# A change to a kernel

A Trainium2 kernel in Tile. Each change is traced through the code before it is run; then its result is given, and at the end why.

## The inputs

From the reference program:

~~~python
D_MODEL = 1024
BATCH = 1
SEQ = 256
DEPTH = 1
RET_HEADS = 8
RET_DK = 64
RET_DV = 128
RET_CHUNK = 128
DIFF_HEADS = 8
DIFF_DK = 64
DIFF_DV = 2 * DIFF_DK
Q_BLOCK = 128
EPS = 1e-6
RET_QK = RET_HEADS * RET_DK
RET_V = RET_HEADS * RET_DV
DIFF_QK = DIFF_HEADS * 2 * DIFF_DK
DIFF_V = DIFF_HEADS * DIFF_DV
IN_SPLITS = (RET_QK, RET_QK, RET_V, RET_V, DIFF_QK, DIFF_QK, DIFF_V, DIFF_V, D_MODEL, D_MODEL)
N_IN = 2 * RET_QK + 2 * RET_V + 2 * DIFF_QK + 2 * DIFF_V + 2 * D_MODEL
DEPTH_2 = 2
N_A = DEPTH_2 // 2
N_B = DEPTH_2 - N_A
N_HEADS = 16
HEAD_DIM = D_MODEL // N_HEADS
D_FF = 2816
CONV_WIDTH = 31
RMS_EPS = 1e-6
LN_EPS = 1e-5
HALF_STEP = 0.5
_drawn_inputs = setup_inputs
def setup_inputs(seed=0):
    out = dict(first_inputs(seed))
    for name, value in second_inputs(seed + 1).items():
        if name != "x":
            out[name + "_2"] = value
    return out
def setup_inputs(seed=0):
    import zlib
    import numpy as np
    out = dict(_drawn_inputs(seed))
    spreads = {}
    factors = {'ret_norm_g': 8.0,
     'diff_q_norm_g': 8.0,
     'diff_k_norm_g': 8.0,
     'diff_lq1': 200.0,
     'diff_lk1': 46.352,
     'diff_lq2': 8.0,
     'diff_lk2': 8.0,
     'diff_sub_norm_g': 8.0,
     'ffn1_norm_2': 5.305,
     'mix_norm_2': 4.666,
     'ffn2_norm_2': 6.256,
     'conv_b_pw1_2': 32.222,
     'conv_b_dw_2': 22.959,
     'conv_ln_g_2': 19.764,
     'conv_ln_b_2': 39.9,
     'conv_b_pw2_2': 28.198,
     'kv_norm_2': 18.5,
     'final_norm_2': 25.778}
    for name, (base, spread) in spreads.items():
        noise = np.random.default_rng([zlib.crc32(name.encode()), seed]).standard_normal(out[name].shape)
        drawn = base * np.exp(spread * noise) if base else spread * noise
        out[name] = __import__('jax').numpy.asarray(drawn.astype(out[name].dtype))
    for name, factor in factors.items():
        out[name] = (out[name] * factor).astype(out[name].dtype)
    return out
~~~

## The kernel

This version passes the check below. Parts that the changes do not touch are left out, as marked.

~~~python
from contextlib import ExitStack
import numpy as np
import concourse.bass as bass
import concourse.tile as tile
from concourse import mybir
F32 = mybir.dt.float32
F32R = mybir.dt.float32r
AF = mybir.ActivationFunctionType
ALU = mybir.AluOpType
AX = mybir.AxisListType
P = 128
S = 256
D = 1024
KD = D // P
DFF = 2816
KF = DFF // P
FSPLIT = (0, 8, 15, 22)
TAPS = 31
PAD = TAPS - 1
EPS = 1e-6
LN_EPS = 1e-5
NEG = -1.0e30
LAM_INIT = 0.2
SLOT = KD * P
_PCOLS = [
# ... lines 26 to 29 left out
PCOL = {}
NPC = 0
for _n, _w in _PCOLS:
    PCOL[_n] = NPC
    NPC += _w
_CCOLS = [("ident", 128), ("dist", 384), ("tri", 128), ("smask", 384), ("decay", 8 * 256)]
CCOL = {}
NCC = 0
# ... lines 38 to 40 left out
class Weights:
    def __init__(self, nc, raw, hi, lo, order, ahead_dma, ahead_split):
        self.nc, self.raw, self.hi, self.lo = nc, raw, hi, lo
        self.order = order
        self.ad, self.asp = ahead_dma, ahead_split
        self.raws, self.pairs = [], []
        self.pos = 0
    def _dma(self, i):
        ap = self.order[i]
        n = ap.shape[1] * ap.shape[2]
        t = self.raw.tile([P, SLOT], F32, tag="wraw", name=f"wraw{i}")
        self.nc.sync.dma_start(out=t[:, :n], in_=ap.rearrange("p a b -> p (a b)"))
        self.raws.append(t)
    def _split(self, i):
        ap = self.order[i]
        n = ap.shape[1] * ap.shape[2]
        r = self.raws[i]
        h = self.hi.tile([P, SLOT], F32R, tag="whi", name=f"whi{i}")
        l = self.lo.tile([P, SLOT], F32R, tag="wlo", name=f"wlo{i}")
        self.nc.scalar.activation(h[:, :n], r[:, :n], AF.Copy)
        self.nc.vector.tensor_tensor(l[:, :n], r[:, :n], h.bitcast(F32)[:, :n], op=ALU.subtract)
        self.raws[i] = None
        sh = dict(a=ap.shape[1])
        self.pairs.append((
            h[:, :n].rearrange("p (a b) -> p a b", **sh), l[:, :n].rearrange("p (a b) -> p a b", **sh)
        ))
    def fill(self):
        last = len(self.order)
        while len(self.pairs) < min(self.pos + self.asp, last):
            while len(self.raws) < min(len(self.pairs) + self.ad, last):
                self._dma(len(self.raws))
            self._split(len(self.pairs))
        while len(self.raws) < min(len(self.pairs) + self.ad, last):
            self._dma(len(self.raws))
    def next(self):
        self.fill()
        w = self.pairs[self.pos]
        self.pairs[self.pos] = None
        self.pos += 1
        return w
class Rows:
    def __init__(self, gens=()):
        self.q = list(gens)
    def add(self, g):
        self.q.append(g)
    def tick(self):
        for g in list(self.q):
            try:
                next(g)
            except StopIteration:
                self.q.remove(g)
    def drain(self):
        while self.q:
            self.tick()
def block_kernel(tc, A, out, taps=None):
    nc = tc.nc
    taps = taps or {}
    es = ExitStack()
    with es:
        body(es, tc, nc, A, out, taps)
def body(es, tc, nc, A, out, taps):
    PSUM = bass.MemoryType.PSUM
    const = es.enter_context(tc.tile_pool(name="const", bufs=1))
    rawp = es.enter_context(tc.tile_pool(name="rawp", bufs=5))
    hip = es.enter_context(tc.tile_pool(name="hip", bufs=5))
    lop = es.enter_context(tc.tile_pool(name="lop", bufs=5))
    xp = es.enter_context(tc.tile_pool(name="xp", bufs=1))
    small = es.enter_context(tc.tile_pool(name="small", bufs=2))
    plin = es.enter_context(tc.tile_pool(name="plin", bufs=3, space=PSUM))
    psc = es.enter_context(tc.tile_pool(name="psc", bufs=2, space=PSUM))
    pat = es.enter_context(tc.tile_pool(name="pat", bufs=2, space=PSUM))
    psm = es.enter_context(tc.tile_pool(name="psm", bufs=1, space=PSUM))
    es.enter_context(tc.manual_schedule())
    def tap(name, t, shape):
        if name in taps:
            nc.sync.dma_start(out=taps[name], in_=t)
    w_in = A["w_in"]
    order = []
# ... lines 119 to 131 left out
    def ffn_order(nm, l):
        o = []
        for f in range(KF):
            o += [A[nm + "g"][l, f], A[nm + "u"][l, f]]
        for n in range(KD):
            o += [A[nm + "d"][l, n][:, a:b, :] for a, b in zip(FSPLIT, FSPLIT[1:])]
        return o
    order += ffn_order("f1", 0)
    for c in range(KD):
# ... lines 141 to 146 left out
    order += [A["w_v"][c] for c in range(4)]
    order += [A["w_q"][c] for c in range(4, 8)]
    order += [A["w_v"][c] for c in range(4, 8)]
    order += [A["w_ao"][c] for c in range(KD)]
    order += ffn_order("f2", 1)
    W = Weights(nc, rawp, hip, lop, order, 5, 4)
    h = [xp.tile([P, S], F32, name=f"h{k}") for k in range(KD)]
    prm = const.tile([P, NPC], F32, name="prm")
    W._dma(0)
    nc.scalar.dma_start(out=prm, in_=A["params"])
    for k in range(KD):
        (nc.scalar if k % 2 else nc.gpsimd).dma_start(out=h[k], in_=A["x"][:, k, :])
    cst = const.tile([P, 1024], F32, name="cst")
    nc.gpsimd.dma_start(out=cst, in_=A["consts"][:, 0:1024])
    def pc(name, j=0):
        c = PCOL[name] + j
        return prm[:, c:c + 1]
    def cc(name):
        o, n = CCOL[name]
        return cst[:, o:o + n]
    ident = cc("ident")
    ones = const.tile([P, P], F32, name="ones")
    nc.vector.memset(ones, 1.0)
    epst = const.tile([P, 2], F32, name="epst")
    nc.vector.memset(epst[:, 0:1], EPS)
    nc.vector.memset(epst[:, 1:2], LN_EPS)
    half = const.tile([P, 2], F32, name="half")
    nc.vector.memset(half, 0.0)
    nc.vector.memset(half[0:64, 0:1], 1.0)
    nc.vector.memset(half[64:128, 1:2], 1.0)
    ident_r = const.tile([P, P], F32R, name="ident_r")
    nc.scalar.activation(ident_r, ident, AF.Copy)
    def mm(o, l, r, start, stop, **kw):
        nc.tensor.matmul(o, l, r, start=start, stop=stop, **kw)
    def mm3(o, wh, wl, xh, xl, start, stop, **kw):
        mm(o, wh, xh, start, False, **kw)
        mm(o, wh, xl, False, False, **kw)
        mm(o, wl, xh, False, stop, **kw)
    def split(dst_hi, dst_lo, src):
        nc.scalar.activation(dst_hi, src, AF.Copy)
        nc.vector.tensor_tensor(dst_lo, src, dst_hi.bitcast(F32), op=ALU.subtract)
    xpool = {"x": xp}
    def newx(tag):
        xp = xpool[tag]
        return (
            [xp.tile([P, S], F32R, tag=f"{tag}h{k}", name=f"{tag}h{k}") for k in range(KD)],
            [xp.tile([P, S], F32R, tag=f"{tag}l{k}", name=f"{tag}l{k}") for k in range(KD)],
        )
    class Norm:
        def __init__(self, targets, stats=True):
            self.targets = targets
            self.x = [newx(t) for t, _, _ in targets]
            self.stats = stats
            self.acc = None
        def chunk(self, k):
            for (tag, gn, gj), (xh, xl) in zip(self.targets, self.x):
                g = pc(gn, gj + k)
                nc.scalar.activation(xh[k], h[k], AF.Copy, scale=g)
                nc.vector.scalar_tensor_tensor(
                    out=xl[k], in0=h[k], scalar=g, in1=xh[k].bitcast(F32),
                    op0=ALU.mult, op1=ALU.subtract)
            if not self.stats:
                return
            if k == 0:
                self.acc = small.tile([P, S], F32, tag="nacc", name="nacc")
                nc.gpsimd.tensor_tensor(self.acc, h[k], h[k], op=ALU.mult)
            elif k < KD - 1:
                sq = small.tile([P, S], F32, tag="nsq", name="nsq")
                nc.gpsimd.tensor_tensor(sq, h[k], h[k], op=ALU.mult)
                nc.gpsimd.tensor_tensor(self.acc, self.acc, sq, op=ALU.add)
            else:
                self.sq = small.tile([P, S], F32, tag="nsq7", name="nsq7")
                nc.scalar.activation(self.sq, h[k], AF.Square)
        def finish(self):
            ss = psm.tile([P, 512], F32, tag="sm", name="ss")
            for t in range(2):
                for j, src in enumerate((self.acc, self.sq)):
                    mm(ss[:, t:t + 1], src[:, t * P:(t + 1) * P], ones[:, 0:1], j == 0, j == 1)
            r = small.tile([P, 2], F32, tag="rtok", name="rtok")
            nc.scalar.activation(r, ss[:, 0:2], AF.Sqrt, scale=1.0 / D, bias=epst[:, 0:1])
            self.rtok = small.tile([P, 2], F32, tag="rtok2", name="rtok2")
            nc.vector.reciprocal(self.rtok, r)
            rb = psm.tile([P, 512], F32, tag="sm", name="rb")
            for t in range(2):
                mm(rb[:, t * P:(t + 1) * P], self.rtok[:, t:t + 1].to_broadcast([P, P]), ident, True, True)
            self.R = small.tile([P, S], F32, tag="R", name="R")
            nc.scalar.activation(self.R, rb[:, 0:S], AF.Copy)
            self.R2 = self.R[:, None, :].to_broadcast([P, 2, S])
    bg = Rows()
    def lin1(ps, xh, xl, kn=KD):
        wh, wl = W.next()
        for k in range(kn):
            mm3(ps, wh[:, k, :], wl[:, k, :], xh[k], xl[k], k == 0, k == kn - 1)
        bg.tick()
    def lin2(ps, xh, xl, late=False, mid=None):
        if late:
            ws = [W.next(), W.next()]
            for c in range(2):
                wh, wl = ws[c]
                for k in range(KD - 1):
                    mm3(ps[:, c * S:(c + 1) * S], wh[:, k, :], wl[:, k, :], xh[k], xl[k],
                        c == 0 and k == 0, False)
            if mid is not None:
                mid()
            k = KD - 1
            for c in range(2):
                wh, wl = ws[c]
                mm3(ps[:, c * S:(c + 1) * S], wh[:, k, :], wl[:, k, :], xh[k], xl[k], False, c == 1)
            bg.tick()
            bg.tick()
        else:
            for c in range(2):
                wh, wl = W.next()
                for k in range(KD):
                    mm3(ps[:, c * S:(c + 1) * S], wh[:, k, :], wl[:, k, :], xh[k], xl[k],
                        c == 0 and k == 0, c == 1 and k == KD - 1)
                bg.tick()
    def lint():
        return plin.tile([P, 512], F32, tag="lin", name="lin")
    def two(ps):
        return ps.rearrange("p (a b) -> p a b", a=2)
    def linv(xh, xl, half_i, dst, rtok, tiles):
        ps = [lint(), lint()]
        for kq in range(tiles):
            wh, wl = W.next()
            for j in range(2):
                k = kq * 2 + j
                for t in range(2):
                    ts = slice(t * P, (t + 1) * P)
                    mm3(ps[t], xh[k][:, ts], xl[k][:, ts], wh[:, j, :], wl[:, j, :],
                        k == 0, k == KD - 1)
            bg.tick()
        for t in range(2):
            nc.scalar.activation(dst[:, t, half_i * 512:(half_i + 1) * 512], ps[t], AF.Copy,
                                 scale=rtok[:, t:t + 1])
    def rsqrt_rows(ss_ps, G, scale, pool):
        r = pool.tile([P, 2 * G], F32, tag="rr", name="rr")
        nc.scalar.activation(r, ss_ps[:, 0:2 * G], AF.Sqrt, scale=scale, bias=epst[:, 0:1])
        r2 = pool.tile([P, 2 * G], F32, tag="rr2", name="rr2")
        nc.vector.reciprocal(r2, r)
        tp = psm.tile([P, 512], F32, tag="sm", name="tp")
        for t in range(2):
            nc.tensor.transpose(tp[0:G, t * P:(t + 1) * P], r2[:, t * G:(t + 1) * G], ident)
        rh = pool.tile([G, S], F32R, tag=f"rh{G}", name="rh")
        rl = pool.tile([G, S], F32R, tag=f"rl{G}", name="rl")
        nc.scalar.activation(rh, tp[0:G, 0:S], AF.Copy)
        nc.vector.tensor_tensor(rl, tp[0:G, 0:S], rh.bitcast(F32), op=ALU.subtract)
        return rh, rl
    b1 = ExitStack()
    s8 = b1.enter_context(tc.tile_pool(name="s8", bufs=8))
    at1 = b1.enter_context(tc.tile_pool(name="at1", bufs=1))
    at2 = b1.enter_context(tc.tile_pool(name="at2", bufs=2))
    def big(name, dt=F32):
        return s8.tile([P, KD, S], dt, tag="s8", name=name)
    decay = at1.tile([P, 8, 256], F32, name="decay")
    nc.gpsimd.dma_start(out=decay, in_=A["consts"][:, 1024:].rearrange("p (a b) -> p a b", a=8))
    dist_r = at1.tile([P, 384], F32R, name="dist_r")
    nc.scalar.activation(dist_r, cc("dist"), AF.Copy)
    idh = at1.tile([P, 8, P], F32R, name="idh")
    for hd in range(8):
        nc.scalar.activation(idh[:, hd, :], ident, AF.Copy, scale=2.0 ** -(hd + 1))
    sel32 = s8.tile([32, 32, 64], F32R, tag="s8", name="sel32")
    nc.scalar.activation(sel32, ident[0:32, 0:32][:, :, None].to_broadcast([32, 32, 64]), AF.Copy)
    lam = at1.tile([P, 4], F32, name="lam")
    prod = at1.tile([P, 2], F32, name="prod")
    nc.vector.tensor_tensor(prod[:, 0:1], pc("lq1"), pc("lk1"), op=ALU.mult)
    nc.vector.tensor_tensor(prod[:, 1:2], pc("lq2"), pc("lk2"), op=ALU.mult)
    lps = psm.tile([P, 512], F32, tag="sm", name="lps")
    mm(lps[:, 0:2], ones, prod, True, True)
    nc.scalar.activation(lam[:, 0:2], lps[:, 0:2], AF.Exp)
    nc.vector.tensor_tensor(lam[:, 2:3], lam[:, 1:2], lam[:, 0:1], op=ALU.subtract)
    nc.vector.tensor_scalar(lam[:, 3:4], lam[:, 2:3], LAM_INIT, None, op0=ALU.subtract)
    qg = at1.tile([P, 1], F32, name="qg")
    nc.vector.tensor_scalar(qg, pc("q_g"), 0.125, None, op0=ALU.mult)
    subg = at1.tile([P, 8], F32, name="subg")
    sg0 = PCOL["sub_g"]
    nc.vector.tensor_scalar(subg, prm[:, sg0:sg0 + 8], 1.0 - LAM_INIT, None, op0=ALU.mult)
    n0 = Norm([("x", "norm_g", 0)])
    for k in range(KD):
        n0.chunk(k)
    xh, xl = n0.x[0]
    qd, kd = big("qd"), big("kd")
    ssd = pat.tile([P, 512], F32, tag="at", name="ssd")
    first = True
    for side, dst in enumerate((qd, kd)):
        for c in range(0, 8, 2):
            ps = lint()
            if first:
                lin2(ps, xh, xl, late=True, mid=n0.finish)
                first = False
            else:
                lin2(ps, xh, xl)
            nc.vector.tensor_tensor(dst[:, c:c + 2, :], two(ps), n0.R2, op=ALU.mult)
            for j in range(2):
                sq = at2.tile([P, S], F32, tag="sq", name="sq")
                nc.gpsimd.tensor_tensor(sq, dst[:, c + j, :], dst[:, c + j, :], op=ALU.mult)
                def stat(sq=sq, g=side * 16 + 2 * (c + j)):
                    yield
                    yield
                    for t in range(2):
                        mm(ssd[:, t * 32 + g:t * 32 + g + 2], sq[:, t * P:(t + 1) * P], half, True, True)
                bg.add(stat())
    vd = big("vd").rearrange("p (t a) s -> p t (a s)", t=2)
    od = big("od")
    ctx = {}
    def qk_norm():
        yield
        yield
        yield
        ctx["rows"] = rsqrt_rows(ssd, 32, 1.0 / 64, at1)
        yield
    def dhead(hd):
        rh, rl = ctx["rows"]
        bc = pat.tile([P, 512], F32, tag="at", name="bc")
        for side in range(2):
            g0 = side * 16 + 2 * hd
            sel = sel32[:, g0:g0 + 2, :].rearrange("p a b -> p (a b)")
            for j, m in enumerate((rh, rl)):
                mm(bc[:, side * S:(side + 1) * S], sel, m, side == 0 and j == 0, side == 1 and j == 1)
        for side, (dst, g) in enumerate(((qd, qg[:, 0:1]), (kd, pc("k_g")))):
            nc.vector.scalar_tensor_tensor(
                out=dst[:, hd, :], in0=dst[:, hd, :], scalar=g, in1=bc[:, side * S:(side + 1) * S],
                op0=ALU.mult, op1=ALU.mult)
        yield
        sc = [psc.tile([P, 512], F32, tag="sc", name="sc") for _ in range(2)]
        for j in range(2):
            pr = slice(64 * j, 64 * j + 64)
            mm(sc[j][:, 0:384], idh[:, hd, :], dist_r, True, False)
            mm(sc[j][:, 0:256], qd[pr, hd, P:S], kd[pr, hd, :], False, False)
            mm(sc[j][:, 256:384], qd[pr, hd, 0:P], kd[pr, hd, 0:P], False, True)
        yield
        pt = at2.tile([P, 2, 384], F32, tag="pt", name="pt")
        st = at2.tile([P, 16], F32, tag="st", name="st")
        for j in range(2):
            for t in range(2):
                cs = slice(0, 256) if t == 0 else slice(256, 384)
                i = 2 * j + t
                nc.vector.tensor_reduce(st[:, i:i + 1], sc[j][:, cs], axis=AX.X, op=ALU.max, negate=True)
                nc.scalar.activation(pt[:, j, cs], sc[j][:, cs], AF.Exp, bias=st[:, i:i + 1],
                                     accum_out=st[:, 4 + i:5 + i])
        yield
        nc.vector.reciprocal(st[:, 8:12], st[:, 4:8])
        nc.vector.tensor_scalar(st[:, 12:14], st[:, 10:12], lam[:, 3:4], None, op0=ALU.mult)
        at = at2.tile([P, 384], F32, tag="a", name="a")
        for t in range(2):
            cs = slice(0, 256) if t == 0 else slice(256, 384)
            nc.vector.tensor_scalar(at[:, cs], pt[:, 0, cs], st[:, 8 + t:9 + t], None, op0=ALU.mult)
            nc.vector.scalar_tensor_tensor(
                out=at[:, cs], in0=pt[:, 1, cs], scalar=st[:, 12 + t:13 + t], in1=at[:, cs],
                op0=ALU.mult, op1=ALU.add)
        yield
        tp = pat.tile([P, 512], F32, tag="at", name="tp")
        nc.tensor.transpose(tp[:, 0:128], at[:, 256:384], ident)
        nc.tensor.transpose(tp[:, 128:256], at[:, 0:128], ident)
        nc.tensor.transpose(tp[:, 256:384], at[:, 128:256], ident)
        aT = at2.tile([P, 384], F32, tag="aT", name="aT")
        nc.scalar.activation(aT, tp[:, 0:384], AF.Copy)
        yield
        pv = pat.tile([P, 512], F32, tag="at", name="pv")
        es_ = slice(hd * P, (hd + 1) * P)
        mm(pv[:, 0:256], vd[:, 0, es_], aT[:, 0:256], True, False)
        mm(pv[:, 128:256], vd[:, 1, es_], aT[:, 256:384], False, True)
        nc.scalar.activation(od[:, hd, :], pv[:, 0:256], AF.Copy)
        yield
    def dgroup():
        yield from qk_norm()
        for hd in range(8):
            live.append(dhead(hd))
            yield
            yield
        ctx["d_started"] = True
    live = []
    def run_live():
        while True:
            for g in list(live):
                try:
                    next(g)
                except StopIteration:
                    live.remove(g)
            if not live and ctx.get("d_started"):
                return
            yield
    bg.add(run_live())
    bg.add(dgroup())
    for hf in range(2):
        linv(xh, xl, hf, vd, n0.rtok, 4)
    qr, kr = at1.tile([P, 4, S], F32, name="qr"), at1.tile([P, 4, S], F32, name="kr")
    for dst in (qr, kr):
        for c in range(0, 4, 2):
            ps = lint()
            lin2(ps, xh, xl)
            nc.vector.tensor_tensor(dst[:, c:c + 2, :], two(ps), n0.R2, op=ALU.mult)
    vr = big("vr").rearrange("p (t a) s -> p t (a s)", t=2)
    for hf in range(2):
        linv(xh, xl, hf, vr, n0.rtok, 4)
    bg.drain()
    orr = big("orr")
    def rhead(hd):
        pr = slice(64 * (hd % 2), 64 * (hd % 2) + 64)
        c = hd // 2
        sc = psc.tile([P, 512], F32, tag="sc", name="sc")
        mm(sc[:, 0:256], kr[pr, c, 0:P], qr[pr, c, :], True, False)
        mm(sc[:, 256:384], kr[pr, c, P:S], qr[pr, c, P:S], False, True)
        yield
        wt = at2.tile([P, 384], F32, tag="a", name="wt")
        nc.vector.tensor_tensor(wt[:, 0:256], sc[:, 0:256], decay[:, hd, :], op=ALU.mult)
        nc.vector.tensor_tensor(wt[:, 256:384], sc[:, 256:384], decay[:, hd, 0:P], op=ALU.mult)
        yield
        pv = pat.tile([P, 512], F32, tag="at", name="pv")
        es_ = slice(hd * P, (hd + 1) * P)
        mm(pv[:, 0:256], vr[:, 0, es_], wt[:, 0:256], True, False)
        mm(pv[:, 128:256], vr[:, 1, es_], wt[:, 256:384], False, True)
        nc.scalar.activation(orr[:, hd, :], pv[:, 0:256], AF.Copy)
        yield
    def head_stats(src, ss):
        for hd in range(8):
            sq = at2.tile([P, S], F32, tag="sq", name="sq")
            nc.gpsimd.tensor_tensor(sq, src[:, hd, :], src[:, hd, :], op=ALU.mult)
            yield
            for t in range(2):
                mm(ss[:, t * 8 + hd:t * 8 + hd + 1], sq[:, t * P:(t + 1) * P], ones[:, 0:1], True, True)
    def gated(src, gate, gcol, rows, dh, dl):
        rh, rl = rows
        for hd in range(8):
            bc = pat.tile([P, 512], F32, tag="at", name="bc")
            sel = ident_r[0:8, hd:hd + 1].to_broadcast([8, P])
            mm(bc[:, 0:S], sel, rh, True, False)
            mm(bc[:, 0:S], sel, rl, False, True)
            nc.vector.scalar_tensor_tensor(out=src[:, hd, :], in0=src[:, hd, :], scalar=gcol(hd), in1=bc[:, 0:S],
                                           op0=ALU.mult, op1=ALU.mult)
            nc.gpsimd.tensor_tensor(src[:, hd, :], src[:, hd, :], gate[:, hd, :], op=ALU.mult)
            yield
            split(dh[:, hd, :], dl[:, hd, :], src[:, hd, :])
    def gates(dst, func):
        for c in range(0, 8, 2):
            ps = lint()
            lin2(ps, xh, xl)
            t = at2.tile([P, 2, S], F32, tag="pt", name="gt")
            nc.vector.tensor_tensor(t, two(ps), n0.R2, op=ALU.mult)
            nc.scalar.activation(dst[:, c:c + 2, :], t, func)
    gd = big("gd")
    ssd2 = pat.tile([P, 512], F32, tag="at", name="ssd2")
    def d_stats():
        yield from head_stats(od, ssd2)
        yield
        ctx["drows"] = rsqrt_rows(ssd2, 8, 1.0 / 128, at1)
    def r_all():
        for hd in range(8):
            yield from rhead(hd)
    bg.add(d_stats())
    gates(gd, AF.Silu)
    bg.drain()
    odh, odl = big("odh", F32R), big("odl", F32R)
    bg.add(gated(od, gd, lambda hd: subg[:, hd:hd + 1], ctx["drows"], odh, odl))
    bg.add(r_all())
    gr = big("gr")
    gates(gr, AF.Silu)
    mgr = big("mgr")
    gates(mgr, AF.Sigmoid)
    bg.drain()
    ssr = pat.tile([P, 512], F32, tag="at", name="ssr")
    def r_stats():
        yield from head_stats(orr, ssr)
        yield
        ctx["rrows"] = rsqrt_rows(ssr, 8, 1.0 / 128, at1)
    bg.add(r_stats())
    mgd = big("mgd")
    gates(mgd, AF.Sigmoid)
    bg.drain()
    orh, orl = big("orh", F32R), big("orl", F32R)
    bg.add(gated(orr, gr, lambda hd: pc("ret_g", hd), ctx["rrows"], orh, orl))
    m = mgd
    odhs, odls = [odh[:, k, :] for k in range(8)], [odl[:, k, :] for k in range(8)]
    for c in range(0, 8, 2):
        ps = lint()
        lin2(ps, odhs, odls)
        nc.vector.tensor_tensor(m[:, c:c + 2, :], two(ps), mgd[:, c:c + 2, :], op=ALU.mult)
    bg.drain()
    orhs, orls = [orh[:, k, :] for k in range(8)], [orl[:, k, :] for k in range(8)]
    mh, ml = big("mh", F32R), big("ml", F32R)
    for c in range(0, 8, 2):
        ps = lint()
        lin2(ps, orhs, orls)
        t = at2.tile([P, 2, S], F32, tag="pt", name="gt")
        nc.vector.tensor_tensor(t, two(ps), mgr[:, c:c + 2, :], op=ALU.mult)
        nc.vector.tensor_tensor(t, t, m[:, c:c + 2, :], op=ALU.add)
        split(mh[:, c:c + 2, :], ml[:, c:c + 2, :], t)
    mhs, mls = [mh[:, k, :] for k in range(8)], [ml[:, k, :] for k in range(8)]
    n1 = Norm([("x", "f1n", 0)])
    for c in range(0, 8, 2):
        ps = lint()
        lin2(ps, mhs, mls, late=(c == 0))
        for j in range(2):
            nc.vector.tensor_tensor(h[c + j], ps[:, j * S:(j + 1) * S], h[c + j], op=ALU.add)
            n1.chunk(c + j)
    for k in range(KD):
        tap(f"b1_{k}", h[k], None)
    b1.close()
    def ffn(norm, nxt):
        xh, xl = norm.x[0]
        with tc.tile_pool(name="mid", bufs=1) as midp, tc.tile_pool(name="ftmp", bufs=3) as ft:
            mh, ml = [], []
            for f in range(KF):
                ps = lint()
                lin2(ps, xh, xl, late=(f == 0), mid=norm.finish if f == 0 and norm.stats else None)
                t = ft.tile([P, 2, S], F32, tag="t", name="t")
                nc.vector.tensor_tensor(t, two(ps), norm.R2, op=ALU.mult)
                sg = ft.tile([P, S], F32, tag="sg", name="sg")
                nc.scalar.activation(sg, t[:, 0, :], AF.Silu)
                mf = ft.tile([P, S], F32, tag="mf", name="mf")
                nc.vector.tensor_tensor(mf, sg, t[:, 1, :], op=ALU.mult)
                a = midp.tile([P, S], F32R, name=f"mh{f}")
                b = midp.tile([P, S], F32R, name=f"ml{f}")
                split(a, b, mf)
                mh.append(a)
                ml.append(b)
            for n in range(KD):
                ps = lint()
                for f0, f1 in zip(FSPLIT, FSPLIT[1:]):
                    wh, wl = W.next()
                    for f in range(f0, f1):
                        k = f - f0
                        mm3(ps[:, 0:S], wh[:, k, :], wl[:, k, :], mh[f], ml[f], f == 0, f == KF - 1)
                nc.vector.scalar_tensor_tensor(out=h[n], in0=ps[:, 0:S], scalar=0.5, in1=h[n],
                                               op0=ALU.mult, op1=ALU.add)
                nxt(n)
    def conv(norm, nxt):
        xh, xl = norm.x[0]
        with tc.tile_pool(name="cv", bufs=1) as cv, tc.tile_pool(name="ct", bufs=3) as ct:
            glu = [cv.tile([P, PAD + S], F32, name=f"glu{c}") for c in range(KD)]
            y = [cv.tile([P, S], F32, name=f"y{c}") for c in range(KD)]
# ... lines 578 to 580 left out
            def tap_w(c, j):
                o = w0 + c * TAPS + j
                return prm[:, o:o + 1]
            mean = psc.tile([P, 512], F32, tag="sc", name="mean")
            om = cv.tile([P, P], F32, name="om")
            nc.vector.memset(om, 1.0 / D)
            def conv_chunk(c):
                nc.vector.tensor_scalar(y[c], glu[c][:, 0:S], tap_w(c, 0), pc("b_dw", c),
                                        op0=ALU.mult, op1=ALU.add)
                for j in range(1, TAPS):
                    nc.vector.scalar_tensor_tensor(out=y[c], in0=glu[c][:, j:j + S], scalar=tap_w(c, j), in1=y[c],
                                                   op0=ALU.mult, op1=ALU.add)
                    if j % 4 == 3:
                        yield
                mm(mean[:, 0:S], om, y[c], c == 0, c == KD - 1)
            def conv_all():
                for c in range(KD):
                    while c >= ctx["glu"]:
                        yield
                    yield from conv_chunk(c)
            ctx["glu"] = 0
            bg.add(conv_all())
            for c in range(KD):
                ps = lint()
                lin2(ps, xh, xl, late=(c == 0), mid=norm.finish if c == 0 else None)
                t = ct.tile([P, 2, S], F32, tag="t", name="t")
                nc.vector.tensor_tensor(t, two(ps), norm.R2, op=ALU.mult)
                sg = ct.tile([P, S], F32, tag="sg", name="sg")
# ... lines 609 to 613 left out
            mn = ct.tile([P, S], F32, tag="mn", name="mn")
            nc.scalar.activation(mn, mean[:, 0:S], AF.Copy)
            var = psc.tile([P, 512], F32, tag="sc", name="var")
            for c in range(KD):
                nc.vector.tensor_tensor(y[c], y[c], mn, op=ALU.subtract)
                sq = ct.tile([P, S], F32, tag="sq", name="sq")
                nc.scalar.activation(sq, y[c], AF.Square)
                for t in range(2):
                    mm(var[:, t:t + 1], sq[:, t * P:(t + 1) * P], ones[:, 0:1],
                       c == 0 and t == 0, c == KD - 1 and t == 1)
            r = ct.tile([P, 4], F32, tag="lr", name="lr")
            nc.scalar.activation(r[:, 0:2], var[:, 0:2], AF.Sqrt, scale=1.0 / D, bias=epst[:, 1:2])
            nc.vector.reciprocal(r[:, 2:4], r[:, 0:2])
            rb = psm.tile([P, 512], F32, tag="sm", name="rb")
            for t in range(2):
                mm(rb[:, t * P:(t + 1) * P], r[:, 2 + t:3 + t].to_broadcast([P, P]), ident, True, True)
            zh, zl = newx("x")
            for c in range(KD):
                nc.vector.tensor_tensor(y[c], y[c], rb[:, 0:S], op=ALU.mult)
                z = ct.tile([P, S], F32, tag="z", name="z")
                nc.scalar.activation(z, y[c], AF.Silu, scale=pc("ln_g", c), bias=pc("ln_b", c))
                split(zh[c], zl[c], z)
            for c in range(0, KD, 2):
                ps = lint()
                lin2(ps, zh, zl, late=(c == 0))
                for j in range(2):
                    n = c + j
                    nc.vector.scalar_tensor_tensor(out=h[n], in0=ps[:, j * S:(j + 1) * S], scalar=pc("b_pw2", n),
                                                   in1=h[n], op0=ALU.add, op1=ALU.add)
                    nxt(n)
    xpool["y"] = es.enter_context(tc.tile_pool(name="yp", bufs=1))
    n2 = Norm([("x", "mixn", 0)])
    ffn(n1, n2.chunk)
    for k in range(KD):
        tap(f"f1_{k}", h[k], None)
    n3 = Norm([("y", "f2n", 0)])
    conv(n2, n3.chunk)
    for k in range(KD):
        tap(f"cv_{k}", h[k], None)
    n4 = Norm([("x", "f1n", 8), ("y", "kvn", 0)])
    ffn(n3, n4.chunk)
    for k in range(KD):
        tap(f"f2_{k}", h[k], None)
    kvp = es.enter_context(tc.tile_pool(name="kvp", bufs=1))
    kt = kvp.tile([P, KD, S], F32, name="kt")
    kvh, kvl = n4.x[1]
    for c in range(0, KD, 2):
        ps = lint()
        lin2(ps, kvh, kvl, late=(c == 0), mid=n4.finish if c == 0 else None)
        nc.vector.tensor_tensor(kt[:, c:c + 2, :], two(ps), n4.R2, op=ALU.mult)
    kv_rtok = kvp.tile([P, 2], F32, name="kv_rtok")
    nc.vector.tensor_copy(kv_rtok, n4.rtok)
    n4.stats = False
    n5 = Norm([("x", "mixn", 8)])
    ffn(n4, n5.chunk)
    for k in range(KD):
        tap(f"l1f1_{k}", h[k], None)
    with tc.tile_pool(name="sa", bufs=1) as sa, tc.tile_pool(name="sb", bufs=2) as sb:
        qt = sa.tile([P, KD, S], F32, name="qt")
        vt = sa.tile([P, 2, D], F32, name="vt")
        ntri = sa.tile([P, P], F32, name="ntri")
        nc.vector.tensor_scalar(ntri, cc("tri"), -1.0, None, op0=ALU.mult)
        nones = sa.tile([P, P], F32, name="nones")
        nc.vector.memset(nones, -1.0)
        smask = sa.tile([P, 384], F32R, name="smask")
        nc.scalar.activation(smask, cc("smask"), AF.Copy)
        xpool["o"] = sa
        oh, ol = newx("o")
        wts = {}
        def shead(hd):
            pr = slice(64 * (hd % 2), 64 * (hd % 2) + 64)
            c = hd // 2
            z = psc.tile([P, 512], F32, tag="sc", name="z")
            mm(z[:, 0:384], ident_r, smask, True, False)
            mm(z[:, 0:256], kt[pr, c, 0:P], qt[pr, c, :], False, False)
            mm(z[:, 256:384], kt[pr, c, P:S], qt[pr, c, P:S], False, True)
            yield
            e = sb.tile([P, 384], F32, tag="e", name="e")
            nc.scalar.activation(e, z[:, 0:384], AF.Abs)
            nc.scalar.activation(e, e, AF.Exp, scale=-1.0)
            nc.scalar.activation(e, e, AF.Ln, bias=1.0)
            sp = sb.tile([P, 384], F32, tag="sp", name="sp")
            nc.vector.scalar_tensor_tensor(out=sp, in0=z[:, 0:384], scalar=0.0, in1=e, op0=ALU.max, op1=ALU.add)
            yield
            kw = dict(skip_group_check=True)
            mm(z[:, 0:256], ntri, sp[:, 0:256], False, False, **kw)
            mm(z[:, 128:256], nones, sp[:, 256:384], False, False, **kw)
            mm(z[:, 256:384], ntri, sp[:, 256:384], False, True, **kw)
            yield
            wt = sa.tile([P, 384], F32, tag="wt", bufs=10, name="wt")
            nc.scalar.activation(wt, z[:, 0:384], AF.Exp)
            wts[hd] = wt
        pvs = {}
        def spv(c):
            pv = pat.tile([P, 512], F32, tag="at", name="pv")
            for j in range(2):
                hd = 2 * c + j
                ds_ = slice(hd * 64, hd * 64 + 64)
                pr = slice(64 * j, 64 * j + 64)
                wt = wts.pop(hd)
                mm(pv[pr, 0:256], vt[:, 0, ds_], wt[:, 0:256], True, False)
                mm(pv[pr, 128:256], vt[:, 1, ds_], wt[:, 256:384], False, True)
            of = sb.tile([P, S], F32, tag="of", name="of")
            nc.vector.tensor_copy(of, pv[:, 0:256])
            split(oh[c], ol[c], of)
        def heads(cs):
            for c in cs:
                while c >= ctx["q"]:
                    yield
                a, b = shead(2 * c), shead(2 * c + 1)
                for _ in range(4):
                    for g in (a, b):
                        try:
                            next(g)
                        except StopIteration:
                            pass
                    yield
        def pvgen(cs, hf):
            for c in cs:
                while ctx["v"] <= hf or 2 * c + 1 not in wts:
                    yield
                yield
                spv(c)
                yield
# ... lines 738 to 766 left out
    with tc.tile_pool(name="fin", bufs=2) as fin:
        for k in range(KD):
            o = fin.tile([P, S], F32, tag="o", bufs=4, name="o")
# ... lines 770 to 774 left out
    def put(name, a):
        o, n = CCOL[name]
        c[:, o:o + n] = a.reshape(P, n)
# ... lines 778 to 780 left out
    dist = P + p - k
    dist = np.where(dist >= 0, -dist.astype(np.float64), -(2.0 ** 110))
# ... lines 783 to 785 left out
    sm = np.where(p < q, 0.0, NEG)
# ... lines 787 to 790 left out
    for hd in range(8):
# ... lines 792 to 795 left out
def _lay(w):
    k, n = w.shape[-2:]
    lead = w.shape[:-2]
    w = w.reshape(*lead, k // P, P, n // P, P)
    return np.moveaxis(w, [-4, -3, -2, -1], [-2, -3, -4, -1])
def _lay_v(w):
    return w.reshape(4, 2, P, 2, 512).transpose(3, 0, 2, 1, 4).reshape(8, P, 2, 512)
def _lay_down(w):
    return w.reshape(2, KF, P, KD, P).transpose(0, 3, 2, 1, 4)
def _cols(v):
    return np.asarray(v).reshape(-1, P).T
def layout(inp):
    g = {k: np.asarray(v) for k, v in inp.items()}
    A = {}
# ... lines 810 to 827 left out
    prm = np.zeros((P, NPC), np.float32)
    def put(name, a):
        prm[:a.shape[0], PCOL[name]:PCOL[name] + a.shape[1]] = a
# ... lines 831 to 833 left out
    for nm, src in (("q_g", "diff_q_norm_g"), ("k_g", "diff_k_norm_g")):
# ... lines 835 to 851 left out
def kernel(**inputs):
# ... lines 853 to 856 left out
    for name, a in layout(inputs).items():
        arrays[f"in_{name}_dram"] = a
        args[name] = nc.dram_tensor(f"in_{name}_dram", a.shape, mybir.dt.from_np(a.dtype), kind="ExternalInput").ap()
    out = nc.dram_tensor("out_0_dram", (P, KD, S), F32, kind="ExternalOutput").ap()
# ... lines 861 to 865 left out
~~~

## The check

Each version is built for the chip and then run in the instruction-level simulator with its race detector on. The run must end, and the outputs must be finite and agree with the reference within bounds. A version can fail by a data race, a semaphore race, a deadlock, NaN or inf, wrong values, a read of memory that it has not written, or a refusal by the build. The simulator fills memory that was never written with NaN and refuses most reads of bytes that still belong to an earlier tile. Tile gives a tile its slot at its first write; tiles of one tag take their slots in the order in which the code first writes them, while other ready work may be reordered; a deadlock over slots is found when the kernel is built.

## Change 1, to the kernel above

~~~diff
--- before.py
+++ after.py
@@ -72,6 +72,10 @@
             self._split(len(self.pairs))
         while len(self.raws) < min(len(self.pairs) + self.ad, last):
             self._dma(len(self.raws))
+    def fill1(self):
+        while len(self.raws) < 3:
+            self._dma(len(self.raws))
+        self._split(0)
     def next(self):
         self.fill()
         w = self.pairs[self.pos]
@@ -150,12 +154,13 @@
     order += [A["w_ao"][c] for c in range(KD)]
     order += ffn_order("f2", 1)
     W = Weights(nc, rawp, hip, lop, order, 5, 4)
-    h = [xp.tile([P, S], F32, name=f"h{k}") for k in range(KD)]
+    h_all = xp.tile([P, KD, S], F32, name="h_all")
+    h = [h_all[:, k, :] for k in range(KD)]
     prm = const.tile([P, NPC], F32, name="prm")
+    nc.scalar.dma_start(out=prm, in_=A["params"])
+    nc.sync.dma_start(out=h_all[:, 0:2, :], in_=A["x"][:, 0:2, :])
     W._dma(0)
-    nc.scalar.dma_start(out=prm, in_=A["params"])
-    for k in range(KD):
-        (nc.scalar if k % 2 else nc.gpsimd).dma_start(out=h[k], in_=A["x"][:, k, :])
+    nc.sync.dma_start(out=h_all[:, 2:8, :], in_=A["x"][:, 2:8, :])
     cst = const.tile([P, 1024], F32, name="cst")
     nc.gpsimd.dma_start(out=cst, in_=A["consts"][:, 0:1024])
     def pc(name, j=0):
@@ -170,12 +175,14 @@
     epst = const.tile([P, 2], F32, name="epst")
     nc.vector.memset(epst[:, 0:1], EPS)
     nc.vector.memset(epst[:, 1:2], LN_EPS)
-    half = const.tile([P, 2], F32, name="half")
-    nc.vector.memset(half, 0.0)
-    nc.vector.memset(half[0:64, 0:1], 1.0)
-    nc.vector.memset(half[64:128, 1:2], 1.0)
+    zsel = const.tile([P, 64], F32, name="zsel")
+    nc.gpsimd.memset(zsel, 0.0)
+    nc.gpsimd.memset(zsel[0:64, 31:32], 1.0)
+    nc.gpsimd.memset(zsel[64:128, 32:33], 1.0)
+    zone = const.tile([P, 16], F32, name="zone")
+    nc.gpsimd.memset(zone, 0.0)
+    nc.gpsimd.memset(zone[:, 7:8], 1.0)
     ident_r = const.tile([P, P], F32R, name="ident_r")
-    nc.scalar.activation(ident_r, ident, AF.Copy)
     def mm(o, l, r, start, stop, **kw):
         nc.tensor.matmul(o, l, r, start=start, stop=stop, **kw)
     def mm3(o, wh, wl, xh, xl, start, stop, **kw):
@@ -218,20 +225,19 @@
                 self.sq = small.tile([P, S], F32, tag="nsq7", name="nsq7")
                 nc.scalar.activation(self.sq, h[k], AF.Square)
         def finish(self):
+            nc.vector.tensor_tensor(self.acc, self.acc, self.sq, op=ALU.add)
             ss = psm.tile([P, 512], F32, tag="sm", name="ss")
+            mm(ss[:, 0:S], ones, self.acc, True, True)
+            self.R = small.tile([P, S], F32, tag="R", name="R")
+            nc.scalar.activation(self.R, ss[:, 0:S], AF.Sqrt, scale=1.0 / D, bias=epst[:, 0:1])
+            nc.vector.reciprocal(self.R, self.R)
+            self.R2 = self.R[:, None, :].to_broadcast([P, 2, S])
+        def tokens(self):
+            rt = pat.tile([P, 512], F32, tag="at", name="rt")
             for t in range(2):
-                for j, src in enumerate((self.acc, self.sq)):
-                    mm(ss[:, t:t + 1], src[:, t * P:(t + 1) * P], ones[:, 0:1], j == 0, j == 1)
-            r = small.tile([P, 2], F32, tag="rtok", name="rtok")
-            nc.scalar.activation(r, ss[:, 0:2], AF.Sqrt, scale=1.0 / D, bias=epst[:, 0:1])
-            self.rtok = small.tile([P, 2], F32, tag="rtok2", name="rtok2")
-            nc.vector.reciprocal(self.rtok, r)
-            rb = psm.tile([P, 512], F32, tag="sm", name="rb")
-            for t in range(2):
-                mm(rb[:, t * P:(t + 1) * P], self.rtok[:, t:t + 1].to_broadcast([P, P]), ident, True, True)
-            self.R = small.tile([P, S], F32, tag="R", name="R")
-            nc.scalar.activation(self.R, rb[:, 0:S], AF.Copy)
-            self.R2 = self.R[:, None, :].to_broadcast([P, 2, S])
+                mm(rt[:, t:t + 1], self.R[:, t * P:(t + 1) * P], ident[:, 0:1], True, True)
+            self.rtok = const.tile([P, 2], F32, tag="rtok", name="rtok")
+            nc.vector.tensor_copy(self.rtok, rt[:, 0:2])
     bg = Rows()
     def lin1(ps, xh, xl, kn=KD):
         wh, wl = W.next()
@@ -279,18 +285,13 @@
         for t in range(2):
             nc.scalar.activation(dst[:, t, half_i * 512:(half_i + 1) * 512], ps[t], AF.Copy,
                                  scale=rtok[:, t:t + 1])
-    def rsqrt_rows(ss_ps, G, scale, pool):
-        r = pool.tile([P, 2 * G], F32, tag="rr", name="rr")
-        nc.scalar.activation(r, ss_ps[:, 0:2 * G], AF.Sqrt, scale=scale, bias=epst[:, 0:1])
-        r2 = pool.tile([P, 2 * G], F32, tag="rr2", name="rr2")
-        nc.vector.reciprocal(r2, r)
-        tp = psm.tile([P, 512], F32, tag="sm", name="tp")
-        for t in range(2):
-            nc.tensor.transpose(tp[0:G, t * P:(t + 1) * P], r2[:, t * G:(t + 1) * G], ident)
+    def rsqrt_rows(ss, G, scale, pool):
+        r = pool.tile([G, S], F32, tag="rr", name="rr")
+        nc.scalar.activation(r, ss, AF.Sqrt, scale=scale, bias=epst[0:G, 0:1])
+        nc.vector.reciprocal(r, r)
         rh = pool.tile([G, S], F32R, tag=f"rh{G}", name="rh")
         rl = pool.tile([G, S], F32R, tag=f"rl{G}", name="rl")
-        nc.scalar.activation(rh, tp[0:G, 0:S], AF.Copy)
-        nc.vector.tensor_tensor(rl, tp[0:G, 0:S], rh.bitcast(F32), op=ALU.subtract)
+        split(rh, rl, r)
         return rh, rl
     b1 = ExitStack()
     s8 = b1.enter_context(tc.tile_pool(name="s8", bufs=8))
@@ -298,41 +299,47 @@
     at2 = b1.enter_context(tc.tile_pool(name="at2", bufs=2))
     def big(name, dt=F32):
         return s8.tile([P, KD, S], dt, tag="s8", name=name)
-    decay = at1.tile([P, 8, 256], F32, name="decay")
-    nc.gpsimd.dma_start(out=decay, in_=A["consts"][:, 1024:].rearrange("p (a b) -> p a b", a=8))
-    dist_r = at1.tile([P, 384], F32R, name="dist_r")
-    nc.scalar.activation(dist_r, cc("dist"), AF.Copy)
-    idh = at1.tile([P, 8, P], F32R, name="idh")
-    for hd in range(8):
-        nc.scalar.activation(idh[:, hd, :], ident, AF.Copy, scale=2.0 ** -(hd + 1))
-    sel32 = s8.tile([32, 32, 64], F32R, tag="s8", name="sel32")
-    nc.scalar.activation(sel32, ident[0:32, 0:32][:, :, None].to_broadcast([32, 32, 64]), AF.Copy)
-    lam = at1.tile([P, 4], F32, name="lam")
-    prod = at1.tile([P, 2], F32, name="prod")
-    nc.vector.tensor_tensor(prod[:, 0:1], pc("lq1"), pc("lk1"), op=ALU.mult)
-    nc.vector.tensor_tensor(prod[:, 1:2], pc("lq2"), pc("lk2"), op=ALU.mult)
-    lps = psm.tile([P, 512], F32, tag="sm", name="lps")
-    mm(lps[:, 0:2], ones, prod, True, True)
-    nc.scalar.activation(lam[:, 0:2], lps[:, 0:2], AF.Exp)
-    nc.vector.tensor_tensor(lam[:, 2:3], lam[:, 1:2], lam[:, 0:1], op=ALU.subtract)
-    nc.vector.tensor_scalar(lam[:, 3:4], lam[:, 2:3], LAM_INIT, None, op0=ALU.subtract)
-    qg = at1.tile([P, 1], F32, name="qg")
-    nc.vector.tensor_scalar(qg, pc("q_g"), 0.125, None, op0=ALU.mult)
-    subg = at1.tile([P, 8], F32, name="subg")
-    sg0 = PCOL["sub_g"]
-    nc.vector.tensor_scalar(subg, prm[:, sg0:sg0 + 8], 1.0 - LAM_INIT, None, op0=ALU.mult)
     n0 = Norm([("x", "norm_g", 0)])
     for k in range(KD):
         n0.chunk(k)
+        if k == 1:
+            W.fill1()
     xh, xl = n0.x[0]
+    def setup():
+        nc.scalar.activation(ident_r, ident, AF.Copy)
+        decay = at1.tile([P, 8, 256], F32, name="decay")
+        nc.gpsimd.dma_start(out=decay, in_=A["consts"][:, 1024:].rearrange("p (a b) -> p a b", a=8))
+        dist_r = at1.tile([P, 384], F32R, name="dist_r")
+        nc.scalar.activation(dist_r, cc("dist"), AF.Copy)
+        idh = at1.tile([P, 8, P], F32R, name="idh")
+        for hd in range(8):
+            nc.scalar.activation(idh[:, hd, :], ident, AF.Copy, scale=2.0 ** -(hd + 1))
+        sel32 = s8.tile([32, 32, 64], F32R, tag="s8", name="sel32")
+        nc.scalar.activation(sel32, ident[0:32, 0:32][:, :, None].to_broadcast([32, 32, 64]), AF.Copy)
+        lam = at1.tile([P, 4], F32, name="lam")
+        prod = at1.tile([P, 2], F32, name="prod")
+        nc.vector.tensor_tensor(prod[:, 0:1], pc("lq1"), pc("lk1"), op=ALU.mult)
+        nc.vector.tensor_tensor(prod[:, 1:2], pc("lq2"), pc("lk2"), op=ALU.mult)
+        lps = psm.tile([P, 512], F32, tag="sm", name="lps")
+        mm(lps[:, 0:2], ones, prod, True, True)
+        nc.scalar.activation(lam[:, 0:2], lps[:, 0:2], AF.Exp)
+        nc.vector.tensor_tensor(lam[:, 2:3], lam[:, 1:2], lam[:, 0:1], op=ALU.subtract)
+        nc.vector.tensor_scalar(lam[:, 3:4], lam[:, 2:3], LAM_INIT, None, op0=ALU.subtract)
+        qg = at1.tile([P, 1], F32, name="qg")
+        nc.vector.tensor_scalar(qg, pc("q_g"), 0.125, None, op0=ALU.mult)
+        subg = at1.tile([P, 8], F32, name="subg")
+        sg0 = PCOL["sub_g"]
+        nc.vector.tensor_scalar(subg, prm[:, sg0:sg0 + 8], 1.0 - LAM_INIT, None, op0=ALU.mult)
+        return decay, dist_r, idh, sel32, lam, qg, subg
     qd, kd = big("qd"), big("kd")
-    ssd = pat.tile([P, 512], F32, tag="at", name="ssd")
     first = True
     for side, dst in enumerate((qd, kd)):
         for c in range(0, 8, 2):
             ps = lint()
             if first:
-                lin2(ps, xh, xl, late=True, mid=n0.finish)
+                lin2(ps, xh, xl)
+                n0.finish()
+                ssd = psm.tile([P, 512], F32, tag="sm", name="ssd")
                 first = False
             else:
                 lin2(ps, xh, xl)
@@ -343,9 +350,11 @@
                 def stat(sq=sq, g=side * 16 + 2 * (c + j)):
                     yield
                     yield
-                    for t in range(2):
-                        mm(ssd[:, t * 32 + g:t * 32 + g + 2], sq[:, t * P:(t + 1) * P], half, True, True)
+                    mm(ssd[0:32, 0:S], zsel[:, 31 - g:63 - g], sq, g == 0, g == 30)
                 bg.add(stat())
+        if side == 0:
+            decay, dist_r, idh, sel32, lam, qg, subg = setup()
+            n0.tokens()
     vd = big("vd").rearrange("p (t a) s -> p t (a s)", t=2)
     od = big("od")
     ctx = {}
@@ -353,7 +362,7 @@
         yield
         yield
         yield
-        ctx["rows"] = rsqrt_rows(ssd, 32, 1.0 / 64, at1)
+        ctx["rows"] = rsqrt_rows(ssd[0:32, 0:S], 32, 1.0 / 64, at1)
         yield
     def dhead(hd):
         rh, rl = ctx["rows"]
@@ -463,8 +472,7 @@
             sq = at2.tile([P, S], F32, tag="sq", name="sq")
             nc.gpsimd.tensor_tensor(sq, src[:, hd, :], src[:, hd, :], op=ALU.mult)
             yield
-            for t in range(2):
-                mm(ss[:, t * 8 + hd:t * 8 + hd + 1], sq[:, t * P:(t + 1) * P], ones[:, 0:1], True, True)
+            mm(ss[0:8, 0:S], zone[:, 7 - hd:15 - hd], sq, hd == 0, hd == 7)
     def gated(src, gate, gcol, rows, dh, dl):
         rh, rl = rows
         for hd in range(8):
@@ -485,11 +493,11 @@
             nc.vector.tensor_tensor(t, two(ps), n0.R2, op=ALU.mult)
             nc.scalar.activation(dst[:, c:c + 2, :], t, func)
     gd = big("gd")
-    ssd2 = pat.tile([P, 512], F32, tag="at", name="ssd2")
+    ssd2 = psm.tile([P, 512], F32, tag="sm", name="ssd2")
     def d_stats():
         yield from head_stats(od, ssd2)
         yield
-        ctx["drows"] = rsqrt_rows(ssd2, 8, 1.0 / 128, at1)
+        ctx["drows"] = rsqrt_rows(ssd2[0:8, 0:S], 8, 1.0 / 128, at1)
     def r_all():
         for hd in range(8):
             yield from rhead(hd)
@@ -504,11 +512,11 @@
     mgr = big("mgr")
     gates(mgr, AF.Sigmoid)
     bg.drain()
-    ssr = pat.tile([P, 512], F32, tag="at", name="ssr")
+    ssr = psm.tile([P, 512], F32, tag="sm", name="ssr")
     def r_stats():
         yield from head_stats(orr, ssr)
         yield
-        ctx["rrows"] = rsqrt_rows(ssr, 8, 1.0 / 128, at1)
+        ctx["rrows"] = rsqrt_rows(ssr[0:8, 0:S], 8, 1.0 / 128, at1)
     bg.add(r_stats())
     mgd = big("mgd")
     gates(mgd, AF.Sigmoid)
@@ -661,8 +669,8 @@
         ps = lint()
         lin2(ps, kvh, kvl, late=(c == 0), mid=n4.finish if c == 0 else None)
         nc.vector.tensor_tensor(kt[:, c:c + 2, :], two(ps), n4.R2, op=ALU.mult)
-    kv_rtok = kvp.tile([P, 2], F32, name="kv_rtok")
-    nc.vector.tensor_copy(kv_rtok, n4.rtok)
+    n4.tokens()
+    kv_rtok = n4.rtok
     n4.stats = False
     n5 = Norm([("x", "mixn", 8)])
     ffn(n4, n5.chunk)
~~~

### Trace

1. The diff in order.
- `fill1` issues weight DMAs up to three raws and splits order 0 (tags wraw, whi, wlo).
- `h` becomes views of one `h_all` tile. `x` arrives in two sync DMAs around `W._dma(0)`.
- `half` goes; `zsel` [128,64] and `zone` [128,16] come, written by gpsimd memset. The `ident_r` write moves.
- `finish` is one ones-matmul into `ss` (psm, "sm"). `tokens` uses pat "at" and const tag "rtok".
- `rsqrt_rows` works on [G,S] without a transpose.
- Constants move into `setup()`, including `lps` (psm "sm") and `sel32` (s8).
- `ssd` moves from pat "at" to psm "sm". Its stat matmuls accumulate g = 0..30. `setup()` and `n0.tokens()` run after side 0.
- `head_stats` accumulates 8 rows. `ssd2` and `ssr` move to psm "sm". `kv_rtok` comes from `n4.tokens()`.

2. Does `fill1` upset the weight ring? `W._dma(0)` gives raws=1. `fill1` issues 1 and 2, then splits 0, so pairs=1. At the first `next`, pos=0 and the target is 4 pairs. With pairs=1, raws go up to 6, that is 0..5 over five slots, and raw 5 takes raw 0's slot, whose readers (both split instructions) are already in the code. Middle trip: pairs=2, raws to 7, raw 6 in raw 1's slot after `_split(1)`. At pairs=4, `_dma` goes to 9, with raws 4..8 live: five. In steady state pos=p gives pairs p+4, so hi/lo hold at most four against 5 slots. This holds.

3. `h_all` views. `h[0]`, `h[1]` come from the first DMA and 2..7 from the second; both precede `n0.chunk(0)` in the code. [P,6,256] is a 3-D pattern on both sides and partitions stay in dim 0. Every byte has a writer.

4. `zsel` indices. `zsel[:, 31 - g:63 - g]` at g=0 is columns 31:63: column 31 becomes row 0 (lower 64 partitions) and column 32 row 1. At g=16 it is 15:47, with 31 at row 16 and 32 at row 17. At g=30 it is 1:33, rows 30 and 31. These match the former `half` layout, where row g is the first half and g+1 the second. All other rows add 0. Only g=0 starts, only g=30 stops, and all 32 rows lie in one quadrant of one bank, so this is a single group. `zone[:, 7 - hd:15 - hd]` gives 7:15 at hd=0 and 0:8 at hd=7, row hd each time. Columns are in range.

5. `finish` and `tokens`. `ones` as stationary gives column sums in every partition, so `R` is already broadcast. `Sqrt` then DVE reciprocal in place has identical access patterns. The add takes `self.acc` and `self.sq`, both SBUF at partition 0. `tokens` multiplies `R[:, t*P:(t+1)*P]` by `ident[:, 0:1]`, which selects R[0,m]: the token value on partition m. `rtok` in const with one slot: n0's copy is last read in the second `linv` group, and n4's is written much later. `ident` comes from `cst`, loaded earlier. Values are right.

6. `rsqrt_rows`: `bias=epst[0:G, 0:1]` matches G partitions. `split` reads SBUF `r`. `rh` and `rl` keep shape [G,S]. The "rr" tile of 1024 bytes replaces two small ones; growth is small.

7. Moved constants. `sel32` was first in s8; now qd, sel32, kd is the order of first writes, the same count of tiles over eight slots. `decay`, `idh`, `lam`, `qg`, `subg` are unpacked as locals of `body` before `dhead` runs. `ident_r` is written in `setup()`, ahead of `gated` and `shead`. Nothing reads them on side 0.

8. Now the "sm" tag. The pool is `psm = ... bufs=1`, so one slot is shared by `ss`, `ssd`, `lps`, `ssd2`, `ssr` and the conv `rb`. Does any pair overlap in life? `ss` of `n0.finish()` is written and then read by Sqrt; it is finished before `ssd`.

9. When is `ssd` first written? Side 0, c=0: the first `lin2` ticks with nothing in `bg`, then stats g=0 and g=2 are added. c=2: `lin2` ticks twice, consuming their two yields; g=4, 6 are added. c=4: the first tick runs g=0 and g=2, so `mm(ssd[0:32, 0:S], ...)` with start=True takes the slot. c=6: g=4 and 6 run. When side 0 ends, g=8..14 are still pending and `ssd` holds a half-built group.

10. Then `setup()` runs: `lps = psm.tile(... tag="sm")` and `mm(lps[:, 0:2], ones, prod, True, True)`. This first write of `lps` needs the only slot. That slot is freed only after the last accessor of `ssd`, which is the Sqrt in `rsqrt_rows(ssd[0:32, 0:S], ...)` inside `qk_norm`, after the stop matmul g=30. All of these are traced later: g=8..14 during side 1, g=16..30 on side 1 and in the vd `linv` ticks.

11. Does the issue order let those pass? The body enters `tc.manual_schedule()`, and the generators interleave work by hand, so the code order is read as each engine's order. The TensorE stream then holds: stat g=0..6, the `lps` matmul, the token matmuls, side-1 projections, stats g=8..30. `lps` waits for `ssd`'s release; that release waits for the matmul g=30 behind `lps` on the same engine. ScalarE closes the loop again: `nc.scalar.activation(lam[:, 0:2], lps[:, 0:2], AF.Exp)` stands ahead of the Sqrt that reads `ssd`. This is a cycle.

12. Could reordering rescue it? The stat matmuls do not consume `lam`, so a scheduler free to lift them past `lps` could finish `ssd` first. That would require moving much of side 1 past a blocked PE instruction, against the hand-set order. The Trainium skill's PSUM page says MATMULs start and complete in program order, so once `lps` is issued first the hardware cannot pass it.

13. Was the old arrangement free of this? `ssd` sat in pat "at", and `lps` was written and read before any statistic, so no two "sm" tiles overlapped. The change made both moves at once.

14. The rest of "sm". `ssd2` is read in `d_stats` and drained before `ssr`'s first write; `ssr` drains before `n1.finish`. The conv `rb` follows n2's `ss`. No other overlap.

15. Weighing. Indices, values and the weight ring hold. The one fault is a slot cycle between `ssd` and `lps` over the single "sm" buffer, met when the kernel is built. The forecast is a deadlock; the remaining doubt is whether the scheduler would lift the later statistics over the blocked `lps` matmul, in which case the version would likely pass.

Verdict before the run: it deadlocks (chance of passing: 8 in 100).

### Result

The version deadlocked.

~~~text
DeadlockException: Deadlock detected!
Tile wraw16_514 (needed by I-515, InstDMACopy from kernel.py::52) is waiting for a slot of tag 'wraw' of pool 'rawp' (bufs=5); all of that tag's slots are held by wraw11_308, wraw12_344, wraw13_376, wraw14_412, wraw15_444.
Tile sq_471 (needed by I-472, InstTensorTensor from kernel.py::349) is waiting for a slot of tag 'sq' (without tag= or offset=, a tile's tag is its name) of pool 'at2' (bufs=2); all of that tag's slots are held by sq_403, sq_405.
Tile lps_495 (needed by I-496, InstMatmult from kernel.py::187) is waiting for a slot of tag 'sm' of pool 'psm' (bufs=1); all of that tag's slots are held by ssd_267.
If the tiles on a line above must be live at the same time, raise bufs= for their tag or give some of them another tag.
  line 869, in kernel: with tile.TileContext(nc) as tc:
~~~

## Trying a fix

Steps 10 and 11 found this: lps_495, needed by I-496, waits for the one "sm" slot that ssd_267 holds. The waits of sq_471 and wraw16_514 follow from the same block. Moving lps to pat's empty "at" slots keeps ssd in psm.

~~~diff
--- before.py
+++ after.py
@@ -321,5 +321,5 @@
         nc.vector.tensor_tensor(prod[:, 0:1], pc("lq1"), pc("lk1"), op=ALU.mult)
         nc.vector.tensor_tensor(prod[:, 1:2], pc("lq2"), pc("lk2"), op=ALU.mult)
-        lps = psm.tile([P, 512], F32, tag="sm", name="lps")
+        lps = pat.tile([P, 512], F32, tag="at", name="lps")
         mm(lps[:, 0:2], ones, prod, True, True)
         nc.scalar.activation(lam[:, 0:2], lps[:, 0:2], AF.Exp)
~~~

Before side 1, pat has no live tile: lps takes one of two slots, rt the other, and both are read at once by Exp and tensor_copy, well before dhead writes bc. The matmul then needs nothing behind it, so stats g=8 to 30 can pass. PSUM totals stay at eight banks. Left is a hidden fault in rtok's single slot or in an uncertain SBUF total; both look unlikely. Chance of passing: 85 in 100.

The patched version passed the check.

The run confirms that the slot cycle is gone and that neither `rtok`'s single slot nor the SBUF total hid a second fault, as the forecast judged; the patched version was not run on a chip. The patch cures the fault for the check. It keeps `ssd` in `psm`; `lps` gives up its "sm" slot and uses one of `pat`'s two, so a later "at" tile in that slot waits only for the Exp that reads `lps`.

## Why change 1 failed

The first write of a tile that waits for a slot must not hold up, by an engine's order or through data, any access that must come before that slot's release. The check's rule on slots and first writes, with `bufs=1` on `psm` and each engine held to the code order by `tc.manual_schedule()`, decides the case. Before the change, `ssd` lay in `pat`, and `lps` was written and read before any statistic, which kept the two apart.

On a chip. The build stops while the instructions are being ordered, so no program exists and nothing reaches a chip.

The trace in hindsight. Steps 9 to 11 decided it, and a recount of the pending g=8..14 agrees.

Step 2 is false at "hi/lo hold at most four": a `late=True` `lin2` calls `W.next()` twice before any matmul, so five pairs are live and fill the five slots.

Step 11's reading of `manual_schedule()` as engine order was a guess, which step 12 left open; the result settles that the later statistics were not lifted past `lps`. The pass of the patched version bears out, for the check, the values judged sound in steps 3 to 7 and shows that the weight ring fits its slots. The trace named no second fault, and none showed.

To carry over. When a tile moves into another tag or is held longer, list every other tile of that tag first written between its first write and its last use, including blocks the same change moves. Where the live tiles outnumber the slots, see whether a use that a release needs stands behind the blocked first write, in an engine's order or through data. With generators, count the yields to see which uses are still unissued there.
